# A change to a kernel

A Trainium2 kernel in Tile. Each change is traced through the code before it is run; then its result is given, and at the end why.

## The inputs

From the reference program:

~~~python
D_MODEL = 1024
BATCH = 1
SEQ = 2048
DEPTH = 1
GRID_W = 64
CTX_LEN = 256
D_MIX = D_MODEL
D_ATTN = D_MIX // 2
D_POOL = D_MIX - D_ATTN
MLA_HEADS = 4
QK_NOPE_DIM = 128
QK_ROPE_DIM = 64
QK_HEAD_DIM = QK_NOPE_DIM + QK_ROPE_DIM
V_HEAD_DIM = D_ATTN // MLA_HEADS
Q_LORA_RANK = 256
KV_LORA_RANK = 128
ROPE_AXIS_DIM = QK_ROPE_DIM // 2
ROPE_BASE = 10000.0
POOL_WINDOWS = (2, 4, 8, 16)
POOL_GROUPS = len(POOL_WINDOWS)
POOL_GROUP_DIM = D_POOL // POOL_GROUPS
Q_BLOCK = 128
NORM_EPS = 1e-6
OFF_CQ = 0
OFF_CKV = OFF_CQ + Q_LORA_RANK
OFF_KR = OFF_CKV + KV_LORA_RANK
OFF_GA = OFF_KR + QK_ROPE_DIM
OFF_PIN = OFF_GA + D_ATTN
OFF_GP = OFF_PIN + D_POOL
D_IN_PROJ = OFF_GP + D_POOL
kernel_name = "hymba_mla_pool_adaln_prefix"
_drawn_inputs = setup_inputs
def setup_inputs(seed: int = 0) -> dict:
    key = jax.random.key(seed)
    ks = jax.random.split(key, 20)
    f32 = jnp.float32
    nrm = lambda k, shape, s: jax.random.normal(k, shape, f32) * s
    return {
        "x": nrm(ks[0], (BATCH, SEQ, D_MODEL), 1.0),
        "c": nrm(ks[1], (BATCH, D_MODEL), 1.0),
        "ctx": nrm(ks[2], (BATCH, CTX_LEN, D_MODEL), 1.0),
        "c_ctx": nrm(ks[3], (D_MODEL,), 1.0),
        "w_mod": nrm(ks[4], (DEPTH, D_MODEL, 3 * D_MODEL), 0.5 * D_MODEL ** -0.5),
        "b_mod": nrm(ks[5], (DEPTH, 3 * D_MODEL), 0.02),
        "norm_g": 1.0 + nrm(ks[6], (DEPTH, D_MODEL), 0.1),
        "w_in": nrm(ks[7], (DEPTH, D_MODEL, D_IN_PROJ), D_MODEL ** -0.5),
        "q_lora_g": 1.0 + nrm(ks[8], (DEPTH, Q_LORA_RANK), 0.1),
        "w_uq": nrm(ks[9], (DEPTH, Q_LORA_RANK, MLA_HEADS * QK_HEAD_DIM), Q_LORA_RANK ** -0.5),
        "kv_lora_g": 1.0 + nrm(ks[10], (DEPTH, KV_LORA_RANK), 0.1),
        "w_ukv": nrm(ks[11], (DEPTH, KV_LORA_RANK, MLA_HEADS * (QK_NOPE_DIM + V_HEAD_DIM)), KV_LORA_RANK ** -0.5),
        "q_norm_g": 1.0 + nrm(ks[12], (DEPTH, QK_HEAD_DIM), 0.1),
        "k_norm_g": 1.0 + nrm(ks[13], (DEPTH, QK_HEAD_DIM), 0.1),
        "w_pool": nrm(ks[14], (DEPTH, POOL_GROUPS, POOL_GROUP_DIM, POOL_GROUP_DIM), POOL_GROUP_DIM ** -0.5),
        "pool_scale": 1.0 + nrm(ks[15], (DEPTH, D_POOL), 0.1),
        "w_out": nrm(ks[16], (DEPTH, D_MIX, D_MODEL), D_MIX ** -0.5),
    }
def setup_inputs(seed=0):
    import zlib
    import numpy as np
    out = dict(_drawn_inputs(seed))
    spreads = {}
    factors = {'ctx': 8.0,
     'c_ctx': 8.0,
     'b_mod': 5.518,
     'norm_g': 2.944,
     'q_lora_g': 8.0,
     'w_uq': 4.885,
     'kv_lora_g': 8.0,
     'q_norm_g': 8.0,
     'k_norm_g': 8.0,
     'pool_scale': 4.402}
    for name, (base, spread) in spreads.items():
        noise = np.random.default_rng([zlib.crc32(name.encode()), seed]).standard_normal(out[name].shape)
        drawn = base * np.exp(spread * noise) if base else spread * noise
        out[name] = __import__('jax').numpy.asarray(drawn.astype(out[name].dtype))
    for name, factor in factors.items():
        out[name] = (out[name] * factor).astype(out[name].dtype)
    return out
~~~

## The kernel

This version passes the check below. Parts that the changes do not touch are left out, as marked.

~~~python
from contextlib import ExitStack
import concourse.bass as bass
import concourse.tile as tile
from concourse import mybir
from concourse.masks import make_identity
from concourse._compat import with_exitstack
F32 = mybir.dt.float32
F32R = mybir.dt.float32r
AF = mybir.ActivationFunctionType
ALU = mybir.AluOpType
AX = mybir.AxisListType
# ... lines 12 to 17 stand in the diff
NTOK = 448
HB = 256
NKEY = L + S
NJ = NKEY // 128
EPS = 1e-6
SCALE = DQK ** -0.5
KW, VW = 768, 1152
CHUNKS = ((0, 512), (512, 512), (1024, 512), (1536, 512), (2048, 256))
G_A, G_PIN, G_P = 448, 960, 1472
@with_exitstack
def tile_hybrid_block(ctx: ExitStack, tc: tile.TileContext, x, c, cx, c_ctx, w_mod, b_mod, norm_g,
                      w_in, q_lora_g, w_uq, kv_lora_g, w_ukv, q_norm_g, k_norm_g, w_pool,
                      pool_scale, w_out, rope_t, edge_t, out):
    nc = tc.nc
    x, cx, out = x[0], cx[0], out[0]
    w_mod, w_in, w_uq, w_ukv, w_pool, w_out = (w[0] for w in (w_mod, w_in, w_uq, w_ukv, w_pool, w_out))
    b_mod, norm_g, q_lora_g, kv_lora_g = b_mod[0], norm_g[0], q_lora_g[0], kv_lora_g[0]
    q_norm_g, k_norm_g, pool_scale, c = q_norm_g[0], k_norm_g[0], pool_scale[0], c[0]
    cst = ctx.enter_context(tc.tile_pool(name="cst", bufs=1))
# ... lines 37 to 40 left out
    BUFS = {"W": 5, "B": 8, "M": 6, "T": 10, "U": 5}
    PBUFS = {"A": 5, "X": 2, "O": 1}
# ... lines 43 to 46 left out
    def st(tag, shape, dt=F32):
        return sb.tile([128] + list(shape), dt, tag=tag, bufs=BUFS[tag], name=nm(tag))
    def pt(tag, cols=512):
        return ps.tile([128, cols], F32, tag=tag, bufs=PBUFS[tag], name=nm("p" + tag))
    def small(n, tag):
        return sm.tile([128, n], F32, tag=tag, name=nm(tag))
    def split(src, hi, lo):
        nc.scalar.activation(out=hi, in_=src, func=AF.Copy)
        nc.vector.tensor_tensor(out=lo, in0=src, in1=hi.bitcast(F32), op=ALU.subtract)
    def rsqrt_mean(ssq, n, k, tag):
        t = small(k, tag + "m")
        nc.vector.tensor_scalar(out=t, in0=ssq, scalar1=1.0 / n, scalar2=EPS, op0=ALU.mult, op1=ALU.add)
# ... lines 59 to 61 left out
    kd = dr.tile([H, 3, 128, 3, KW], F32, name="kd")
    vd = dr.tile([H, 2, 128, 2, VW], F32, name="vd")
    qd = dr.tile([H, 128, S], F32, name="qd")
    qrd = dr.tile([2, 128, S], F32, name="qrd")
    gad = dr.tile([H, 128, S], F32, name="gad")
    brd = dr.tile([2, H, 128, S], F32, name="brd")
    gated = dr.tile([D], F32, name="gated")
    rvd = dr.tile([16, 512], F32, name="rvd")
    ident = cst.tile([128, 128], F32, name="ident")
    make_identity(nc, ident)
    nhalf = cst.tile([128, 8], F32, name="nhalf")
    nc.vector.memset(nhalf, -0.5)
# ... lines 74 to 85 stand in the diff
        col = cst.tile([128, n], F32, name=name)
        nc.vector.tensor_copy(out=col, in_=p[:, :n])
        return col
    ccol = to_cols((c, c_ctx), "ccol")
    sc = cst.tile([128, 16], F32, name="sc")
    nc.scalar.activation(out=sc, in_=ccol, func=AF.Silu)
    half_src = {"c": (cx, 0)}
    for i in range(8):
        half_src[i] = (x, i * HB)
    xt = {}
    def load_x(hf):
        src, t0 = half_src[hf]
# ... lines 98 to 180 stand in the diff
    for i, g in ((0, q_norm_g), (1, k_norm_g)):
        nc.sync.dma_start(out=gr[:, i, 0], in_=g[DN:].partition_broadcast(128))
        a, b = (gr[:, i, j].rearrange("p (a b c) -> p a b c", a=2, b=2) for j in range(2))
# ... lines 184 to 235 stand in the diff
                    nc.scalar.activation(out=junk[:, a:b], in_=u[:, a:b], func=AF.Square, accum_out=ssq[:, i:i + 1])
            rkv = rsqrt_mean(ssq[:, 1:2], 128, 1, "kv")
            nc.vector.tensor_scalar(out=u[:, 256:384], in0=u[:, 256:384], scalar1=rkv, scalar2=None, op0=ALU.mult)
            kr = sm.tile([128, DR], F32, tag="krp", bufs=2, name=nm("kr"))
            if is_c:
                nc.gpsimd.tensor_tensor(out=kr, in0=u[:, 384:448], in1=kg, op=ALU.mult)
            else:
                rq = rsqrt_mean(ssq[:, 0:1], QR, 1, "cq")
                nc.vector.tensor_scalar(out=u[:, 0:256], in0=u[:, 0:256], scalar1=rq, scalar2=None, op0=ALU.mult)
                kr2 = sm.tile([128, DR], F32, tag="krq", bufs=2, name=nm("kr2"))
                nc.gpsimd.tensor_tensor(out=kr, in0=u[:, 384:448], in1=tab[:, 2, :], op=ALU.mult)
                uv = u[:, 384:448].rearrange("p (a b c) -> p a b c", a=2, b=2)
                sv = tab[:, 3, :].rearrange("p (a b c) -> p a b c", a=2, b=2)
                kv2 = kr2.rearrange("p (a b c) -> p a b c", a=2, b=2)
                for b in range(2):
                    nc.gpsimd.tensor_tensor(out=kv2[:, :, b, :], in0=uv[:, :, 1 - b, :], in1=sv[:, :, b, :], op=ALU.mult)
                nc.gpsimd.tensor_tensor(out=kr, in0=kr, in1=kr2, op=ALU.add)
            yield
            first = 2 if is_c else 0
            tp = pt("X")
            for i in range(first, 3):
                nc.tensor.transpose(tp[:, i * 128:(i + 1) * 128], u[:, i * 128:(i + 1) * 128], ident)
            lh, ll = st("T", [3, 128], F32R), st("T", [3, 128], F32R)
            tv = tp[:, 0:384].rearrange("p (i n) -> p i n", i=3)
            split(tv[:, first:], lh[:, first:], ll[:, first:])
            yield
            kvp = [pt("A") for _ in range(2)]
            for b in range(2):
                for n, (a, w) in enumerate(((lh, 0), (lh, 1), (ll, 0))):
                    nc.tensor.matmul(kvp[b], lhsT=a[:, 2, :], rhs=ukv[w][b],
                                     start=(n == 0), stop=(n == 2))
            sk = small(H, "sk")
            vh, vl = st("T", [H, 128], F32R), st("T", [H, 128], F32R)
            kn = st("T", [H, 128])
            krs = st("U", [H, DR])
            for b in range(2):
                v4 = kvp[b].rearrange("p (h n) -> p h n", h=2)
                for i in range(2):
                    nc.scalar.activation(out=junk[:, 0:128], in_=v4[:, i, 0:128], func=AF.Square,
                                         accum_out=sk[:, 2 * b + i:2 * b + i + 1])
# ... lines 276 to 286 left out
            vt_, vsl = j // 9, slice((j % 9) * 128, (j % 9 + 1) * 128)
# ... lines 288 to 317 left out
            yield
            tp = pt("X")
            for h in range(H):
                nc.tensor.transpose(tp[:, h * 128:(h + 1) * 128], kn[:, h, :], ident)
            kh, kl = st("T", [H, 128], F32R), st("T", [H, 128], F32R)
            khf, tpf = kh.rearrange("p h n -> p (h n)"), kl.rearrange("p h n -> p (h n)")
            nc.scalar.activation(out=khf, in_=tp, func=AF.Identity, scale=gqk)
            nc.vector.scalar_tensor_tensor(out=tpf, in0=tp, scalar=gqk, in1=khf.bitcast(F32),
                                           op0=ALU.mult, op1=ALU.subtract)
            nc.sync.dma_start(out=kd[:, kt_, :, 0, ksl2].rearrange("h p n -> p h n"), in_=kh.bitcast(F32))
            nc.sync.dma_start(out=kd[:, kt_, :, 1, ksl2].rearrange("h p n -> p h n"), in_=kl.bitcast(F32))
            tp = pt("X")
            for i in range(2):
                nc.tensor.transpose(tp[:, i * 128:(i + 1) * 128],
                                    krs[:, 2 * i:2 * i + 2, :].rearrange("p h n -> p (h n)"), ident)
            rh, rl = st("U", [2, 128], F32R), st("U", [2, 128], F32R)
            split(tp[:, 0:256].rearrange("p (i n) -> p i n", i=2), rh, rl)
# ... lines 335 to 338 left out
            if is_c:
                return
            tp = pt("X")
            for h in range(H):
                nc.tensor.transpose(tp[:, h * 128:(h + 1) * 128], qs[:, h, 0:DN], ident)
            qo = st("T", [H, 128])
            nc.scalar.copy(out=qo.rearrange("p h n -> p (h n)"), in_=tp)
            nc.sync.dma_start(out=qd[:, :, t0:t0 + 128].rearrange("h p n -> p h n"), in_=qo)
            tp = pt("X")
            for i in range(2):
                nc.tensor.transpose(tp[:, i * 128:(i + 1) * 128],
                                    m1[:, 2 * i:2 * i + 2, :].rearrange("p h n -> p (h n)"), ident)
            qro = st("U", [2, 128])
            nc.vector.tensor_copy(out=qro, in_=tp[:, 0:256].rearrange("p (i n) -> p i n", i=2))
            nc.sync.dma_start(out=qrd[:, :, t0:t0 + 128].rearrange("h p n -> p h n"), in_=qro)
    pinc = cst.tile([128, H, 16], F32, name="pinc")
    nc.vector.memset(pinc, 0.0)
    gpc = cst.tile([128, H, 8], F32, name="gpc")
    nc.vector.memset(gpc, 0.0)
    def feat_mm(n, halves, got):
        if n + 1 < 48:
            load_w(n + 1)
        w = wq.pop(0)
        p = pt("A")
        for i, hf in enumerate(halves):
            hi, lo = hT[hf]
            m = 0
            for kt in range(KT):
                for a, b in ((0, hi), (0, lo), (1, hi)):
                    nc.tensor.matmul(p[:, i * HB:(i + 1) * HB], lhsT=w[:, a, kt, :], rhs=b[:, kt, :],
                                     start=(m == 0), stop=(m == 23))
                    m += 1
            if i == 0:
                yield
        got.append(p)
    def feat(b):
        halves = (2 * b, 2 * b + 1)
        t0 = b * 512
        last = t0 + 512 == S
        o0 = max(t0 - 8, 0)
        o1 = S if last else t0 + 504
        a, e = o0 - t0 + 16, o1 - t0 + 16
        for g in range(H):
            got = []
            pin = st("T", [536])
            nc.gpsimd.tensor_copy(out=pin[:, 0:16], in_=pinc[:, g, :])
            yield from feat_mm(b * 12 + g * 3, halves, got)
            nc.scalar.copy(out=pin[:, 16:528], in_=got.pop())
            if last:
# ... lines 388 to 395 left out
            for m in range(1, g + 2):
                lo_, hi_ = rng[m]
                nxt = st("T", [536])
                dl, dh = (1, 0) if m == 1 else (2 ** (m - 2), 2 ** (m - 2))
                nc.vector.tensor_tensor(out=nxt[:, lo_:hi_], in0=cur[:, lo_ - dl:hi_ - dl],
                                        in1=cur[:, lo_ + dh:hi_ + dh], op=ALU.add)
# ... lines 402 to 423 left out
            while n0 < e:
# ... lines 425 to 429 left out
                bo = st("T", [512])
                nc.vector.scalar_tensor_tensor(out=bo[:, 0:n1 - n0], in0=pp[:, 0:n1 - n0], scalar=psc[:, g:g + 1],
                                               in1=gp[:, n0 - 8:n1 - 8], op0=ALU.mult, op1=ALU.mult)
                nc.sync.dma_start(out=brd[1, g, :, t0 + n0 - 16:t0 + n1 - 16], in_=bo[:, 0:n1 - n0])
                n0 = n1
            yield
    def gate_row():
        acc = st("M", [D])
        for k in range(KT):
            yield
            wr = st("M", [D])
            nc.sync.dma_start(out=wr, in_=w_mod[k * 128:(k + 1) * 128, 2 * D:3 * D])
            if k == 0:
                nc.vector.tensor_scalar(out=acc, in0=wr, scalar1=sc[:, 0:1], scalar2=None, op0=ALU.mult)
            else:
                nc.vector.scalar_tensor_tensor(out=acc, in0=wr, scalar=sc[:, k:k + 1], in1=acc,
                                               op0=ALU.mult, op1=ALU.add)
        yield
        g = st("M", [D])
        bm = st("M", [D])
        nc.sync.dma_start(out=bm[0:1, :], in_=b_mod[2 * D:3 * D].unsqueeze(0))
        for n in range(2):
            p = pt("X")
            nc.tensor.matmul(p[0:1, :], lhsT=ones, rhs=acc[:, n * 512:(n + 1) * 512], start=True, stop=True)
            nc.vector.tensor_tensor(out=g[0:1, n * 512:(n + 1) * 512], in0=p[0:1, :],
                                    in1=bm[0:1, n * 512:(n + 1) * 512], op=ALU.add)
        nc.sync.dma_start(out=gated.unsqueeze(0), in_=g[0:1, :])
    def run(*gens):
        for g in gens:
            for _ in g:
                pass
    def side(items):
        for it in items:
            if callable(it):
                it()
# ... lines 465 to 485 stand in the diff
    K, V, qop = {}, {}, {}
    def load_k(h, tiles):
        for i in tiles:
            t = st("B", [3, KW], F32R)
            nc.sync.dma_start(out=t.bitcast(F32), in_=kd[h, i])
            K.setdefault(h, []).append(t)
    def load_v(h, tiles=(0, 1)):
        for i in tiles:
            t = st("B", [2, VW], F32R)
            nc.sync.dma_start(out=t.bitcast(F32), in_=vd[h, i])
            V.setdefault(h, []).append(t)
    qraw = {}
    def load_q(blk):
        h, qb = blk
        qn, qr = st("T", [512]), st("T", [512])
        rsl = slice(qb * 32, (qb + 1) * 32)
# ... lines 502 to 507 left out
        qraw[blk] = (qn, qr)
    def split_q(blk):
        h, qb = blk
        qn, qr = qraw.pop(blk)
        t = qslot[(h * 4 + qb) % 2]
        for a, raw in ((0, qn), (2, qr)):
            v = raw.rearrange("p (s n i r) -> p s i n r", s=2, n=4, i=2)
            tv = t.rearrange("p a (s i n r) -> p a s i n r", s=2, n=4, i=2)
            for s in range(2):
                split(v[:, s], tv[:, a, s], tv[:, a + 1, s])
# ... lines 518 to 524 stand in the diff
            i, o = divmod(c0, KW)
            n = min(w, KW - o)
            segs.append((i, o, n))
            c0, w = c0 + n, w - n
        return segs
    def scores(p, i):
        blk = blocks[p // 2]
        kt, q = K[blk[0]], qop[blk]
        q0 = (p % 2) * 256 + i * 128
        qs = slice(q0, q0 + 128)
        if i == 0:
            if p < 2:
                tbuf.append(st("W", [4, 2, NJ, 32]))
            TP[p] = tbuf[p % 2]
        mx = small(8, "mx")
        sp = []
        for n, (c0, w) in enumerate(CHUNKS):
            b = pt("A" if n < 4 else "X")
            s0 = 0
            for ki, o, sn in ksegs(c0, w):
                for m, (a, c) in enumerate(((0, 0), (0, 1), (1, 0), (2, 2), (3, 2))):
                    nc.tensor.matmul(b[:, s0:s0 + sn], lhsT=q[:, a, qs], rhs=kt[ki][:, c, o:o + sn],
                                     start=(m == 0), stop=(m == 4))
                s0 += sn
            nc.vector.reduce_max(mx[:, n:n + 1], b[:, :w], axis=AX.X)
            sp.append(b)
            if n < 4:
                yield
        ng = small(1, "nm")
# ... lines 554 to 559 stand in the diff
                                 accum_out=rs[:, n:n + 1])
            j0, j1 = c0 // 128, (c0 + w) // 128
            nc.vector.transpose(TP[p][:, :, i, j0:j1, :].rearrange("p q j b -> p j q b"),
                                e[:, :w].rearrange("p (j q b) -> p j q b", q=4, b=32))
        RS.setdefault(p // 2, []).append(rs)
        yield
    PT = {}
    def shuffle(p):
        src = TP.pop(p)
        if p < 2:
            pbuf.append(st("W", [4, 2, NJ, 32]))
# ... lines 571 to 591 stand in the diff
            if j2 == 0:
                halves(0)
                halves(1)
# ... lines 595 to 607 stand in the diff
        s4 = small(4, "s4")
        for i in range(4):
            nc.vector.reduce_sum(s4[:, i:i + 1], RS[n][i], axis=AX.X)
        nc.vector.reciprocal(out=s4, in_=s4)
        b = pt("X")
        nc.tensor.transpose(b[0:4, 0:128], s4, ident)
        rr = sm.tile([4, 128], F32, tag="rr", bufs=2, name=nm("rr"))
        nc.vector.tensor_copy(out=rr, in_=b[0:4, 0:128])
        nc.sync.dma_start(out=rvd[n].rearrange("(s n i r) -> s i n r", s=2, n=4, i=2)[0],
                          in_=rr[0:2].rearrange("i (n r) -> i n r", n=4))
        nc.sync.dma_start(out=rvd[n].rearrange("(s n i r) -> s i n r", s=2, n=4, i=2)[1],
                          in_=rr[2:4].rearrange("i (n r) -> i n r", n=4))
        rb = st("T", [512])
        nc.sync.dma_start(out=rb, in_=rvd[n].partition_broadcast(128))
        ga = st("T", [512])
        nc.sync.dma_start(out=ga, in_=gad[h, :, qb * 512:(qb + 1) * 512])
        nc.gpsimd.tensor_tensor(out=ga.rearrange("p (r n) -> p r n", n=16),
                                in0=ga.rearrange("p (r n) -> p r n", n=16),
                                in1=rb.rearrange("p (n r) -> p r n", n=16), op=ALU.mult)
        return ga
    def finish(n, gau):
        h, qb = blocks[n]
        br = st("T", [512])
        nc.vector.tensor_tensor(out=br.rearrange("p (r n) -> p r n", n=16),
                                in0=O.pop(n).rearrange("p (n r) -> p r n", n=16),
# ... lines 633 to 654 stand in the diff
        for p in range(NP):
            if p % 2 == 0 and p // 2 + 1 < len(blocks):
# ... lines 657 to 664 stand in the diff
                    if gc % 20 == 15 and p // 2 + 1 < len(blocks):
                        split_q(blocks[p // 2 + 1])
                    while done < (gc - LAG) * 9 / PER:
# ... lines 668 to 679 stand in the diff
        if b:
            run(prod(2 * b + 1))
            if b < 3:
                load_x(2 * b + 2)
# ... lines 684 to 689 stand in the diff
            if step == Q_AT:
                load_k(0, (2,))
                load_q(blocks[0])
                load_v(0, (1,))
                qw = st("W", [2, 4, 512], F32R)
                qslot.extend(qw[:, i] for i in range(2))
                split_q(blocks[0])
            if step >= ATT_AT:
                for _ in range(min(ATT_N, 10 - (step - ATT_AT) * ATT_N)):
                    next(at)
            step += 1
    for _ in at:
        pass
    out_weights()
    for _ in pg:
        pass
    gb = st("M", [D])
    nc.sync.dma_start(out=gb, in_=gated.partition_broadcast(128))
    for t2 in range(8):
        t0 = t2 * HB
        br = st("B", [8, HB])
# ... lines 711 to 731 stand in the diff
        'w_ukv', 'q_norm_g', 'k_norm_g', 'w_pool', 'pool_scale', 'w_out']
_TABS = ('rope_t', 'edge_t')
def _shape_tables():
    import numpy as np
    row = np.repeat(np.arange(S // 64, dtype=np.float32), 64)
    colp = np.tile(np.arange(64, dtype=np.float32), S // 64)
    inv = np.float32(10000.0) ** (-np.arange(16, dtype=np.float32) / np.float32(16))
    ar, ak = row[:, None] * inv, colp[:, None] * inv
# ... lines 740 to 743 left out
    rope = np.stack([cos, sin], axis=1).reshape(16, 128, 2, DR)
    edge = np.ones((4, 16), np.float32)
# ... lines 746 to 751 left out
def kernel(**inputs):
# ... lines 753 to 755 left out
    from concourse import mybir as _mybir
    from concourse.bass_utils import run_bass_kernel_spmd as _run
# ... lines 758 to 761 left out
    for name, a in vals:
        arrays[f"in_{name}_dram"] = a
        args.append(nc.dram_tensor(f"in_{name}_dram", a.shape, _mybir.dt.from_np(a.dtype), kind="ExternalInput").ap())
    args.append(nc.dram_tensor("out_0_dram", (1, S, D), F32, kind="ExternalOutput").ap())
# ... lines 766 to 769 left out
~~~

## The check

Each version is built for the chip and then run in the instruction-level simulator with its race detector on. The run must end, and the outputs must be finite and agree with the reference within bounds. A version can fail by a data race, a semaphore race, a deadlock, NaN or inf, wrong values, a read of memory that it has not written, or a refusal by the build. The simulator fills memory that was never written with NaN and refuses most reads of bytes that still belong to an earlier tile. Tile gives a tile its slot at its first write; tiles of one tag take their slots in the order in which the code first writes them, while other ready work may be reordered; a deadlock over slots is found when the kernel is built. The race detector takes semaphore waits and drains, with what follows from them, as order. Queue order serves between TensorE's matmuls and transposes, except in the row-tile case below; on another engine it does not order a compute instruction's write after an earlier compute instruction's read, whatever the distance. It also counts as data races, when nothing orders them, two engines on one PSUM bank and 32-partition quadrant, reads included; two matmuls from different row tiles of one tiling mode into one bank and quadrant; and two Pool instructions in which different Q7 cores both read or both write the same 16 partitions, the cores being counted from each operand's start partition. A wait on an engine's compute instruction covers its earlier compute instructions. Most reads of SBUF or PSUM bytes last written under another tensor's name are refused, padding included.

## Change 1, to the kernel above

~~~diff
--- before.py
+++ after.py
@@ -12,6 +12,8 @@
 S, L, D = 2048, 256, 1024
 KT = D // 128
 H = 4
+KPS = (6, 8, 8, 8)
+MOD_ACT = (0, 1)
 DN, DR, DV = 128, 64, 128
 DQK = DN + DR
 QR = 256
@@ -74,12 +76,21 @@
     junk = cst.tile([128, D], mybir.dt.bfloat16, name="junk")
     ones = cst.tile([128, 1], F32, name="ones")
     nc.vector.memset(ones, 1.0)
+    queue = []
+    def load(out, in_):
+        d = nc.sync.dma_start(out=out, in_=in_)
+        if queue:
+            if queue[-1] is not None:
+                tc.add_manual_dep(d.ins, queue[-1].name, mybir.DependencyInfo(
+                    mybir.DependencyClass.NoSync, mybir.DependencyReason.DATA), reason="order of the first loads")
+            queue.append(d.ins)
+    queue.append(None)
     def to_cols(vecs, name):
         rows = st("T", [128])
         n = 0
         for v in vecs:
             k = v.shape[0] // 128
-            nc.sync.dma_start(out=rows[n:n + k, :], in_=v.rearrange("(a b) -> a b", b=128))
+            load(out=rows[n:n + k, :], in_=v.rearrange("(a b) -> a b", b=128))
             n += k
         p = pt("X")
         nc.tensor.transpose(p[:, :n], rows[0:n, :], ident[0:n, 0:n])
@@ -98,83 +109,154 @@
         t = st("B", [2, D])
         xt[hf] = t
         for k in range(2):
-            nc.sync.dma_start(out=t[:, k], in_=src[t0 + k * 128:t0 + (k + 1) * 128, :])
+            load(out=t[:, k], in_=src[t0 + k * 128:t0 + (k + 1) * 128, :])
             ssq = small(1, "xs")
             nc.scalar.activation(out=junk, in_=t[:, k], func=AF.Square, accum_out=ssq)
             r = rsqrt_mean(ssq, D, 1, "x")
             nc.vector.tensor_scalar(out=t[:, k], in0=t[:, k], scalar1=r, scalar2=None, op0=ALU.mult)
-    scv = sc.rearrange("p (s k) -> p k s", k=KT)
-    mcols = []
-    for part in (1, 0):
-        mp = [pt("A") for _ in range(2)]
-        for k2 in range(KT // 2):
-            wr = st("B", [2, D])
-            nc.sync.dma_start(out=wr, in_=w_mod[k2 * 256:(k2 + 1) * 256, part * D:(part + 1) * D].rearrange("(k p) n -> p k n", p=128))
-            for kk in range(2):
-                k = 2 * k2 + kk
-                for n in range(2):
-                    nc.tensor.matmul(mp[n][0:2, :], lhsT=scv[:, k, :], rhs=wr[:, kk, n * 512:(n + 1) * 512],
-                                     start=(k == 0), stop=(k == KT - 1))
-        if part:
-            load_x(0)
-        mrow = st("M", [D])
-        nc.scalar.copy(out=mrow[0:2, 0:512], in_=mp[0][0:2, :])
-        nc.vector.tensor_copy(out=mrow[0:2, 512:1024], in_=mp[1][0:2, :])
-        mc = pt("X")
-        mcv = mc[:, 0:16].rearrange("p (k s) -> p k s", s=2)
-        for k in range(KT):
-            nc.tensor.transpose(mcv[:, k, :], mrow[0:2, k * 128:(k + 1) * 128], ident[0:2, 0:2])
-        if part:
-            col = to_cols((norm_g, b_mod, q_lora_g, kv_lora_g, q_norm_g[0:128], k_norm_g[0:128], pool_scale), "col")
-            normc, bmc = col[:, 0:8], col[:, 8:32]
-            qlc, kvlc, psc = col[:, 32:34], col[:, 34:35], col[:, 37:41]
-        modc = cst.tile([128, KT, 2], F32, name=f"modc{part}")
-        nc.vector.tensor_tensor(out=modc, in0=mcv, in1=bmc[:, part * 8:part * 8 + 8].unsqueeze(2).broadcast_to([128, KT, 2]),
-                                op=ALU.add)
-        mcols.append(modc)
-    ac, shc = cst.tile([128, KT, 2], F32, name="ac"), mcols[1]
-    nc.vector.scalar_tensor_tensor(out=ac, in0=mcols[0], scalar=1.0, in1=normc.unsqueeze(2).broadcast_to([128, KT, 2]),
-                                   op0=ALU.add, op1=ALU.mult)
     FORDER = [(f, g) for g in range(H) for f in (G_PIN, G_P, G_A)]
     wq = []
     def load_w(n):
         f, g = FORDER[n % 12]
         raw = st("M", [KT, 128])
-        nc.sync.dma_start(out=raw, in_=w_in[:, f + g * 128:f + (g + 1) * 128].rearrange("(k p) n -> p k n", p=128))
+        load(out=raw, in_=w_in[:, f + g * 128:f + (g + 1) * 128].rearrange("(k p) n -> p k n", p=128))
         w = st("B", [2, KT, 128], F32R)
         split(raw, w[:, 0], w[:, 1])
         wq.append(w)
-    load_w(0)
-    load_x(1)
     wth = [st("B", [2304], F32R) for _ in range(2)]
     wtl = st("W", [4608], F32R)
     wtok = [[w[:, 0:1792].rearrange("p (k n) -> p k n", k=4) for w in wth],
             [wtl[:, i * 1792:(i + 1) * 1792].rearrange("p (k n) -> p k n", k=4) for i in range(2)]]
     ukv = [[w[:, 1792:2304] for w in wth], [wtl[:, 3584 + i * 512:4096 + i * 512] for i in range(2)]]
-    for kk in range(4):
+    def load_wtok(kk):
         raw = st("M", [2, NTOK])
-        nc.sync.dma_start(out=raw, in_=w_in[kk * 256:(kk + 1) * 256, 0:NTOK].rearrange("(k p) n -> p k n", p=128))
+        load(out=raw, in_=w_in[kk * 256:(kk + 1) * 256, 0:NTOK].rearrange("(k p) n -> p k n", p=128))
         k0 = kk % 2 * 2
         split(raw, wtok[0][kk // 2][:, k0:k0 + 2, :], wtok[1][kk // 2][:, k0:k0 + 2, :])
+    scv = sc.rearrange("p (s k) -> p k s", k=KT)
+    modc = cst.tile([128, 4, 4, 2], F32, name="modc")
+    ac, shc = cst.tile([128, KT, 2], F32, name="ac"), cst.tile([128, KT, 2], F32, name="shc")
+    accx = st("B", [4, 512])
+    hT = {}
+    for hf in range(2):
+        hw = st("W", [2, KT, HB], F32R)
+        hT[hf] = (hw[:, 0], hw[:, 1])
+    def mod_cols(b, s):
+        sl = slice(2 * b, 2 * b + 2)
+        nc.vector.scalar_tensor_tensor(out=ac[:, sl, s], in0=modc[:, b, 0:2, s], scalar=1.0, in1=normc[:, sl],
+                                       op0=ALU.add, op1=ALU.mult)
+        nc.vector.tensor_copy(out=shc[:, sl, s], in_=modc[:, b, 2:4, s])
+    def produce(t, hf, k2):
+        si = 1 if hf == "c" else 0
+        hi, lo = hT[hf]
+        p = pt("X")
+        pv = p.rearrange("p (k n) -> p k n", k=2)
+        for kk in range(2):
+            for k in range(2):
+                kt = k2 * 2 + kk
+                nc.tensor.transpose(pv[:, kk, k * 128:(k + 1) * 128], t[:, k, kt * 128:(kt + 1) * 128], ident)
+        h = st("T", [2, HB])
+        for kk in range(2):
+            kt = k2 * 2 + kk
+            if kk in MOD_ACT:
+                nc.scalar.activation(out=h[:, kk, :], in_=pv[:, kk, :], func=AF.Identity,
+                                     scale=ac[:, kt, si:si + 1], bias=shc[:, kt, si:si + 1])
+            else:
+                nc.vector.tensor_scalar(out=h[:, kk, :], in0=pv[:, kk, :], scalar1=ac[:, kt, si:si + 1],
+                                        scalar2=shc[:, kt, si:si + 1], op0=ALU.mult, op1=ALU.add)
+        split(h, hi[:, k2 * 2:k2 * 2 + 2, :], lo[:, k2 * 2:k2 * 2 + 2, :])
+    def tok_mm(p, hf, k, kts):
+        hi, lo = hT[hf]
+        c0 = QR if hf == "c" else 0
+        for kt in kts:
+            wh, wl = (w[kt // 4][:, kt % 4, c0:NTOK] for w in wtok)
+            for n, (a, b) in enumerate(((hi, wh), (hi, wl), (lo, wh))):
+                nc.tensor.matmul(p[:, c0:NTOK], lhsT=a[:, kt, k * 128:(k + 1) * 128], rhs=b,
+                                 start=(kt == 0 and n == 0), stop=(kt == KT - 1 and n == 2))
+    tokp = {}
+    for b in range(4):
+        wm = st("W", [KT, 2, 256])
+        src = w_mod[:, 0:2 * D].rearrange("(k p) (s n) -> p k s n", p=128, s=2)[:, :, :, b * 256:(b + 1) * 256]
+        for k2 in range(KT // 2):
+            for s_ in range(2):
+                load(out=wm[:, 2 * k2:2 * k2 + 2, s_], in_=src[:, 2 * k2:2 * k2 + 2, 1 - s_])
+        wmf = wm.rearrange("p k s n -> p k (s n)")
+        if b == 0:
+            load_x(0)
+            col = to_cols((norm_g, b_mod[0:2 * D]), "col")
+            normc, bmc = col[:, 0:8], col[:, 8:24]
+        load_wtok(b)
+        if b == 0:
+            load_x(1)
+        if b == 1:
+            col = to_cols((q_lora_g, kv_lora_g, q_norm_g[0:128], k_norm_g[0:128], pool_scale), "col2")
+            qlc, kvlc, psc = col[:, 0:2], col[:, 2:3], col[:, 5:9]
+        KP = KPS[b]
+        mp = pt("O")
+        for k in range(KP):
+            nc.tensor.matmul(mp[0:2, :], lhsT=scv[:, k, :], rhs=wmf[:, k, :], start=(k == 0), stop=(k == KT - 1))
+        if KP < KT:
+            acc = st("T", [512])
+            for k in range(KP, KT):
+                for eng, o, s in ((nc.vector, acc, 0), (nc.gpsimd, accx[:, b, :], 1)):
+                    if k == KP:
+                        eng.tensor_scalar(out=o, in0=wmf[:, k, :], scalar1=scv[:, k, s:s + 1], scalar2=None, op0=ALU.mult)
+                    else:
+                        eng.scalar_tensor_tensor(out=o, in0=wmf[:, k, :], scalar=scv[:, k, s:s + 1], in1=o,
+                                                 op0=ALU.mult, op1=ALU.add)
+            nc.tensor.matmul(mp[0:1, :], lhsT=ones, rhs=acc, start=False, stop=True)
+        mrow = st("T", [512])
+        nc.scalar.copy(out=mrow[0:2, :], in_=mp[0:2, :])
+        mc = pt("X")
+        mcv = mc[:, 0:8].rearrange("p (k s) -> p k s", s=2)
+        for i in range(4):
+            nc.tensor.transpose(mcv[:, i, :], mrow[0:2, i * 128:(i + 1) * 128], ident[0:2, 0:2])
+        for i, o in ((0, 8), (1, 0)):
+            nc.vector.tensor_tensor(out=modc[:, b, 2 * i:2 * i + 2, :], in0=mcv[:, 2 * i:2 * i + 2, :],
+                                    in1=bmc[:, o + 2 * b:o + 2 * b + 2].unsqueeze(2).broadcast_to([128, 2, 2]), op=ALU.add)
+        mod_cols(b, 0)
+        for hf in range(2):
+            produce(xt[hf], hf, b)
+            for k in range(2):
+                if b == 0:
+                    tokp[hf, k] = pt("A")
+                tok_mm(tokp[hf, k], hf, k, (2 * b, 2 * b + 1))
+    xt.clear()
+    def ctx_cols():
+        for b in range(4):
+            if KPS[b] < KT:
+                p = pt("O")
+                nc.tensor.matmul(p[0:1, :], lhsT=ones, rhs=accx[:, b, :], start=True, stop=True)
+                row = st("T", [512])
+                nc.scalar.copy(out=row[0:1, :], in_=p[0:1, :])
+                mc = pt("X")
+                for i in range(4):
+                    nc.tensor.transpose(mc[:, i:i + 1], row[0:1, i * 128:(i + 1) * 128], ident[0:1, 0:1])
+                nc.vector.tensor_tensor(out=modc[:, b, :, 1], in0=mc[:, 0:4], in1=modc[:, b, :, 1], op=ALU.add)
+            mod_cols(b, 1)
+            yield
+    load_w(0)
     uw_ = st("W", [4608], F32R)
     uq = [uw_[:, i * 1536:(i + 1) * 1536].rearrange("p (k n) -> p k n", k=2) for i in range(2)]
     wp_ = st("M", [2, H, 128], F32R)
     wph, wpl = wp_[:, 0], wp_[:, 1]
-    raw = st("M", [H, 128])
-    nc.sync.dma_start(out=raw, in_=w_pool.rearrange("g c d -> c g d"))
-    split(raw, wph, wpl)
-    raw = st("M", [H * 256])
-    nc.sync.dma_start(out=raw, in_=w_ukv)
-    nc.vector.tensor_scalar(out=raw, in0=raw, scalar1=kvlc, scalar2=None, op0=ALU.mult)
-    for i in range(2):
-        split(raw[:, i * 512:(i + 1) * 512], ukv[0][i], ukv[1][i])
-    for k in range(2):
-        raw = st("M", [H * DQK])
-        nc.sync.dma_start(out=raw, in_=w_uq[k * 128:(k + 1) * 128, :])
-        nc.vector.tensor_scalar(out=raw, in0=raw, scalar1=qlc[:, k:k + 1], scalar2=None, op0=ALU.mult)
-        split(raw, uq[0][:, k, :], uq[1][:, k, :])
+    def load_rest():
+        raw = st("M", [H * 256])
+        load(out=raw, in_=w_ukv)
+        nc.vector.tensor_scalar(out=raw, in0=raw, scalar1=kvlc, scalar2=None, op0=ALU.mult)
+        for i in range(2):
+            split(raw[:, i * 512:(i + 1) * 512], ukv[0][i], ukv[1][i])
+        for k in range(2):
+            raw = st("M", [H * DQK])
+            load(out=raw, in_=w_uq[k * 128:(k + 1) * 128, :])
+            nc.vector.tensor_scalar(out=raw, in0=raw, scalar1=qlc[:, k:k + 1], scalar2=None, op0=ALU.mult)
+            split(raw, uq[0][:, k, :], uq[1][:, k, :])
+        raw = st("M", [H, 128])
+        load(out=raw, in_=w_pool.rearrange("g c d -> c g d"))
+        split(raw, wph, wpl)
+    load_rest()
     gqk = cst.tile([128, 1], F32, name="gqk")
-    nc.vector.tensor_tensor(out=gqk, in0=col[:, 35:36], in1=col[:, 36:37], op=ALU.mult)
+    nc.vector.tensor_tensor(out=gqk, in0=col[:, 3:4], in1=col[:, 4:5], op=ALU.mult)
     edge = cst.tile([128, 4, 16], F32, name="edge")
     nc.sync.dma_start(out=edge, in_=edge_t.partition_broadcast(128))
     gr = cst.tile([128, 2, 2, DR], F32, name="gr")
@@ -184,52 +266,34 @@
         for j in range(2):
             nc.vector.tensor_copy(out=b[:, :, j], in_=a[:, :, 1 - j])
     kg = gr[:, 1, 0]
-    hT = {}
     def prod(hf):
         if hf not in xt:
             load_x(hf)
         t = xt.pop(hf)
-        si = 1 if hf == "c" else 0
         hw = st("W", [2, KT, HB], F32R)
-        hi, lo = hw[:, 0], hw[:, 1]
-        hT[hf] = (hi, lo)
+        hT[hf] = (hw[:, 0], hw[:, 1])
         for k2 in range(KT // 2):
-            p = pt("X")
-            pv = p.rearrange("p (k n) -> p k n", k=2)
-            for kk in range(2):
-                for k in range(2):
-                    kt = k2 * 2 + kk
-                    nc.tensor.transpose(pv[:, kk, k * 128:(k + 1) * 128], t[:, k, kt * 128:(kt + 1) * 128], ident)
-            h = st("T", [2, HB])
-            for kk in range(2):
-                kt = k2 * 2 + kk
-                nc.vector.tensor_scalar(out=h[:, kk, :], in0=pv[:, kk, :], scalar1=ac[:, kt, si:si + 1],
-                                        scalar2=shc[:, kt, si:si + 1], op0=ALU.mult, op1=ALU.add)
-            split(h, hi[:, k2 * 2:k2 * 2 + 2, :], lo[:, k2 * 2:k2 * 2 + 2, :])
+            produce(t, hf, k2)
             yield
     def tok(hf, k):
-        hi, lo = hT[hf]
         is_c = hf == "c"
         c0 = QR if is_c else 0
-        if not is_c:
-            cs = st("U", [2, DR])
-            nc.sync.dma_start(out=cs, in_=rope_t[hf * 2 + k])
-            tab = st("U", [4, DR])
-            nc.gpsimd.tensor_tensor(out=tab.rearrange("p (a b) d -> p a b d", a=2), in0=gr,
-                                    in1=cs.unsqueeze(1).broadcast_to([128, 2, 2, DR]), op=ALU.mult)
         if True:
             j = k if is_c else 2 + hf * 2 + k
             t0 = 0 if is_c else hf * HB + k * 128
-            ksl = slice(k * 128, (k + 1) * 128)
-            p = pt("A")
-            n = 0
-            for kt in range(KT):
-                wh, wl = (w[kt // 4][:, kt % 4, c0:NTOK] for w in wtok)
-                for a, b in ((hi, wh), (hi, wl), (lo, wh)):
-                    nc.tensor.matmul(p[:, c0:NTOK], lhsT=a[:, kt, ksl], rhs=b, start=(n == 0), stop=(n == 23))
-                    n += 1
+            p = tokp.pop((hf, k), None)
+            if p is None:
+                p = pt("A")
+                tok_mm(p, hf, k, range(KT))
             u = st("T", [NTOK])
             nc.scalar.copy(out=u[:, c0:NTOK], in_=p[:, c0:NTOK])
+            yield
+            if not is_c:
+                cs = st("U", [2, DR])
+                nc.sync.dma_start(out=cs, in_=rope_t[hf * 2 + k])
+                tab = st("U", [4, DR])
+                nc.gpsimd.tensor_tensor(out=tab.rearrange("p (a b) d -> p a b d", a=2), in0=gr,
+                                        in1=cs.unsqueeze(1).broadcast_to([128, 2, 2, DR]), op=ALU.mult)
             ssq = small(3, "us")
             for i, (a, b) in enumerate(((0, 256), (256, 384), (384, 448))):
                 if i or not is_c:
@@ -465,21 +529,27 @@
                 yield
             else:
                 yield from it()
-    AT = (0, 1, 3, 5)
     KV_AT, Q_AT, ATT_AT, ATT_N = 76, 84, 88, 2
+    AT = (0, 0, 1, 3, 5)
     TOK_AT = dict(zip([(hf, k) for hf in (0, 1, "c", 2, 3, 4, 5, 6, 7) for k in range(2)],
-                      (0, 4, 8, 12, 16, 20, 25, 30, 35, 40, 48, 52, 56, 60, 66, 70, 74, 78)))
-    PROD_AT = {"c": (4, 2), 2: (20, 1), 4: (40, 2), 6: (56, 2)}
+                      (0, 3, 6, 9, 14, 18, 25, 30, 35, 40, 48, 52, 56, 60, 66, 70, 74, 78)))
+    X_AT = {1: "c", 12: 2}
+    PROD_AT = {"c": (5, 2), 2: (19, 1), 4: (40, 2), 6: (56, 2)}
     GATE_AT = (30, 2)
     plan = {}
     for key, s0 in TOK_AT.items():
         g = tok(*key)
+        if key in tokp:
+            next(g)
         for d in AT:
             plan.setdefault(s0 + d, []).insert(0, g)
     for hf, (s0, d) in PROD_AT.items():
         g = prod(hf)
         for i in range(4):
             plan.setdefault(s0 + d * i, []).append(g)
+    g = ctx_cols()
+    for i in range(5):
+        plan.setdefault(i, []).append(g)
     g = gate_row()
     for i in range(10):
         plan.setdefault(GATE_AT[0] + GATE_AT[1] * i, []).append(g)
@@ -518,7 +588,10 @@
         qop[blk] = t
     qslot, tbuf, pbuf = [], [], []
     blocks = [(h, qb) for h in range(H) for qb in range(4)]
+    NP = 2 * len(blocks)
     TP, RS = {}, {}
+    def flat(t):
+        return t.rearrange("p a b c d -> p (a b c d)")
     def ksegs(c0, w):
         segs = []
         while w:
@@ -554,6 +627,13 @@
         nc.vector.reduce_max(ng, mx[:, 0:5], axis=AX.X)
         nc.vector.tensor_scalar(out=ng, in0=ng, scalar1=-SCALE, scalar2=None, op0=ALU.mult)
         rs = small(5, f"rs{p % 2}{i}")
+        if p == NP - 1:
+            for n, (c0, w) in enumerate(CHUNKS):
+                nc.scalar.activation(out=flat(TP[p])[:, i * NKEY + c0:i * NKEY + c0 + w], in_=sp[n][:, :w], func=AF.Exp,
+                                     bias=ng, scale=SCALE, accum_out=rs[:, n:n + 1])
+            RS.setdefault(p // 2, []).append(rs)
+            yield
+            return
         for n, (c0, w) in enumerate(CHUNKS):
             e = st("T", [512])
             nc.scalar.activation(out=e[:, :w], in_=sp[n][:, :w], func=AF.Exp, bias=ng, scale=SCALE,
@@ -571,21 +651,46 @@
         dst = pbuf[p % 2]
         for iq in range(4):
             for jq in range(4):
-                nc.sync.dma_start(out=dst[32 * jq:32 * jq + 32, iq], in_=src[32 * iq:32 * iq + 32, jq])
+                last = nc.sync.dma_start(out=dst[32 * jq:32 * jq + 32, iq], in_=src[32 * iq:32 * iq + 32, jq])
         PT[p] = dst
+        return last.ins
     O = {}
+    def pv_mm(p, o, j2, t):
+        h = blocks[p // 2][0]
+        for jj in range(2):
+            j = 2 * j2 + jj
+            v = V[h][j // 9]
+            vsl = slice((j % 9) * 128, (j % 9 + 1) * 128)
+            for m, (a, c) in enumerate(((0, 0), (1, 0), (0, 1))):
+                nc.tensor.matmul(o, lhsT=v[:, a, vsl], rhs=t[:, c, jj], start=(j == 0 and m == 0),
+                                 stop=(j == NJ - 1 and m == 2))
+    def out_bank(p):
+        if p // 2 not in O:
+            O[p // 2] = pt("O")
+        return O[p // 2][:, (p % 2) * 256:(p % 2) * 256 + 256]
+    def pv_last(p):
+        o = out_bank(p)
+        e = flat(TP.pop(p))
+        for j2 in range(NJ // 2):
+            b = pt("A")
+            bv = b.rearrange("p (j q i b) -> p j q i b", j=2, q=4, i=2)
+            for jj in range(2):
+                for i in range(2):
+                    j0 = i * NKEY + (2 * j2 + jj) * 128
+                    nc.tensor.transpose(bv[:, jj, :, i, :], e[:, j0:j0 + 128], ident)
+            t = st("M", [2, 2, 8, 32], F32R)
+            split(b.rearrange("p (j x b) -> p j x b", j=2, x=8), t[:, 0], t[:, 1])
+            pv_mm(p, o, j2, t)
+            yield
     def pv(p):
-        blk = blocks[p // 2]
-        if p % 2 == 0:
-            O[p // 2] = pt("O")
-        o = O[p // 2][:, (p % 2) * 256:(p % 2) * 256 + 256]
+        o = out_bank(p)
         src = PT.pop(p).rearrange("p q i j b -> p (q i) j b")
         ts = []
         def halves(j2):
             t = st("M", [2, 2, 8, 32], F32R)
             s2 = src[:, :, 2 * j2:2 * j2 + 2, :].rearrange("p x j b -> p j x b")
             nc.scalar.activation(out=t[:, 0], in_=s2, func=AF.Copy)
-            eng = nc.vector if j2 == 4 else nc.gpsimd
+            eng = nc.vector if j2 == 4 or (p == NP - 2 and j2 % 2) else nc.gpsimd
             eng.tensor_tensor(out=t[:, 1], in0=s2, in1=t[:, 0].bitcast(F32), op=ALU.subtract)
             ts.append(t)
         for j2 in range(NJ // 2):
@@ -595,13 +700,7 @@
             if j2 + 2 < NJ // 2:
                 halves(j2 + 2)
             t = ts.pop(0)
-            for jj in range(2):
-                j = 2 * j2 + jj
-                v = V[blk[0]][j // 9]
-                vsl = slice((j % 9) * 128, (j % 9 + 1) * 128)
-                for m, (a, c) in enumerate(((0, 0), (1, 0), (0, 1))):
-                    nc.tensor.matmul(o, lhsT=v[:, a, vsl], rhs=t[:, c, jj], start=(j == 0 and m == 0),
-                                     stop=(j == NJ - 1 and m == 2))
+            pv_mm(p, o, j2, t)
             yield
     def norm(n):
         h, qb = blocks[n]
@@ -633,22 +732,29 @@
                                 in1=gau.rearrange("p (r n) -> p r n", n=16), op=ALU.mult)
         nc.sync.dma_start(out=brd[0, h, :, qb * 512:(qb + 1) * 512], in_=br)
     wo = []
+    wraw = []
+    def load_wo(k2):
+        raw = st("B", [2, D])
+        nc.sync.dma_start(out=raw, in_=w_out[k2 * 256:(k2 + 1) * 256, :].rearrange("(k p) n -> p k n", p=128))
+        wraw.append(raw)
     def out_weights():
-        for k2 in range(4):
-            raw = st("B", [2, D])
-            nc.sync.dma_start(out=raw, in_=w_out[k2 * 256:(k2 + 1) * 256, :].rearrange("(k p) n -> p k n", p=128))
+        for raw in wraw:
             w = st("W", [2, 2, D], F32R)
             split(raw, w[:, 0], w[:, 1])
             wo.append(w)
-    NP = 2 * len(blocks)
     def pv_all():
-        for p in range(NP):
+        for p in range(NP - 2):
             if p % 2:
                 gau = norm(p // 2)
             yield from pv(p)
             if p % 2:
                 finish(p // 2, gau)
+        gau = norm(NP // 2 - 1)
+        yield from pv_last(NP - 1)
+        yield from pv(NP - 2)
+        finish(NP // 2 - 1, gau)
     LAG, PER = 22, 10
+    K_PF, WO_PF = (3, 4, 5), (28, 29, 30)
     pg = pv_all()
     def attn():
         done = 0
@@ -657,8 +763,6 @@
                 load_q(blocks[p // 2 + 1])
             gc = p * PER
             h = p // 8 + 1
-            if h < H and p % 8 in (4, 5, 6):
-                load_k(h, (p % 8 - 4,))
             for i in range(2):
                 for _ in scores(p, i):
                     gc += 1
@@ -668,12 +772,19 @@
                         next(pg)
                         done += 1
                     yield
-            shuffle(p)
-            if h < H and p % 8 == 7:
-                load_v(h)
-    run(prod(0), prod(1))
-    load_x("c")
-    load_x(2)
+            if p == NP - 1:
+                load_wo(3)
+                return
+            with tc.issue_after(shuffle(p)):
+                if h < H and p % 8 in K_PF:
+                    load_k(h, (K_PF.index(p % 8),))
+                if h < H and p % 8 == 7:
+                    load_v(h, (0,))
+                if 0 < p and p % 8 == 0:
+                    load_v(p // 8, (1,))
+                if p in WO_PF:
+                    load_wo(WO_PF.index(p))
+    queue.clear()
     at = attn()
     step = 0
     for b in range(4):
@@ -684,6 +795,8 @@
         for _ in feat(b):
             for g in plan.pop(step, ()):
                 next(g, None)
+            if step in X_AT:
+                load_x(X_AT[step])
             if step == KV_AT:
                 load_k(0, (0, 1))
                 load_v(0, (0,))
@@ -711,21 +824,25 @@
         nc.sync.dma_start(out=br, in_=brd[:, :, :, t0:t0 + HB].rearrange("a h p n -> p (a h) n"))
         bh, bl = st("B", [8, HB], F32R), st("B", [8, HB], F32R)
         split(br, bh, bl)
+        bank = {}
+        for ks in [range(8)] if t2 else [(2 * i, 2 * i + 1) for i in range(4)]:
+            for k in range(2):
+                for n in range(2):
+                    if (k, n) not in bank:
+                        bank[k, n] = pt("A")
+                    for kt in ks:
+                        w = wo[kt // 2]
+                        for m, (a, c) in enumerate(((bh, 0), (bh, 1), (bl, 0))):
+                            nc.tensor.matmul(bank[k, n], lhsT=a[:, kt, k * 128:(k + 1) * 128],
+                                             rhs=w[:, c, kt % 2, n * 512:(n + 1) * 512],
+                                             start=(kt == 0 and m == 0), stop=(kt == 7 and m == 2))
         for k in range(2):
             xr = st("M", [D])
             nc.sync.dma_start(out=xr, in_=x[t0 + k * 128:t0 + (k + 1) * 128, :])
-            ksl = slice(k * 128, (k + 1) * 128)
             for n in range(2):
                 nsl = slice(n * 512, (n + 1) * 512)
-                b = pt("A")
-                m = 0
-                for kt in range(8):
-                    w = wo[kt // 2]
-                    for a, c in ((bh, 0), (bh, 1), (bl, 0)):
-                        nc.tensor.matmul(b, lhsT=a[:, kt, ksl], rhs=w[:, c, kt % 2, nsl], start=(m == 0), stop=(m == 23))
-                        m += 1
                 o = st("T", [512])
-                nc.vector.tensor_tensor(out=o, in0=b, in1=gb[:, nsl], op=ALU.mult)
+                nc.vector.tensor_tensor(out=o, in0=bank[k, n], in1=gb[:, nsl], op=ALU.mult)
                 nc.gpsimd.tensor_tensor(out=xr[:, nsl], in0=o, in1=xr[:, nsl], op=ALU.add)
             nc.sync.dma_start(out=out[t0 + k * 128:t0 + (k + 1) * 128, :], in_=xr)
 _INS = ['x', 'c', 'ctx', 'c_ctx', 'w_mod', 'b_mod', 'norm_g', 'w_in', 'q_lora_g', 'w_uq', 'kv_lora_g',
~~~

### Trace

1. Hunks in order.
 - Constants `KPS`, `MOD_ACT`.
 - `load()` chains the first SP loads with NoSync edges, and `to_cols` and `load_x` use it.
 - Modulation is rebuilt in four column blocks `b`: `wm` (tag W), `mp` (O), `acc` and `mrow` (T), `accx` (B), `modc`, `ac`, `shc`. `produce` and `tok_mm` are interleaved, with partial sums held in four A banks (`tokp`).
 - `load_rest`, and `col2` with new column numbers.
 - `tok` gains a yield. `AT`, `TOK_AT`, `X_AT`, `PROD_AT` and `ctx_cols` form the new plan.
 - The last score pair stores exp untransposed, `pv_last` transposes it on TensorE, and `pv_mm` and `out_bank` are factored out.
 - `load_wo` prefetches into B, and K/V loads move under `issue_after`.
 - The output loop holds four A banks.

2. Column layout of the modulation. `1 - s_` puts the scale part in `wm[..., 0]` and shift in `wm[..., 1]`, so the 512 columns are 256 scale, then 256 shift. The transposes give `mcv` 0,1 scale and 2,3 shift. Bias offsets are `(0, 8), (1, 0)`: `bmc` is `col[:, 8:24]`, whose columns 8..15 are b_mod's second thousand, the scale. At b=3 they are 14,15 and 6,7. `mod_cols` reads `modc[:, b, 0:2]` as scale. The layout agrees.

3. Is the split sum for b=0 complete? KP=6: matmuls k=0..5 write rows 0 and 1, the first with `start`. k=6,7 go to `acc` on VectorE for c and to `accx[:, 0, :]` on GpSimd for c_ctx. `matmul(mp[0:1, :], lhsT=ones, rhs=acc, start=False, stop=True)` adds to row 0, whose bits are set. The Trainium skill's PSUM page says inactive partitions of a written quadrant keep their data, so row 1 survives as the partial sum. No matmul with `stop` writes row 1 here, and that page says `last_mm` has no observable effect on hardware. For b=1..3 KP=8, so `acc` and `accx` are untouched, and `ctx_cols` skips those rows by `KPS[b] < KT`. At b=0 it adds the ones product to `modc[:, 0, :, 1]`, already holding partial plus bias. All GpSimd operands are SBUF and start at partition 0, so no core crosses partitions.

4. `col2` rows: 2+1+1+1+4 = 9. `qlc` is 0:2, `kvlc` 2:3, q_norm 3, k_norm 4, `psc` 5:9. `gqk` reads 3 and 4 from the reassigned `col`. Agreed.

5. Are `tok_mm`'s operands written first? In block b it reads kt = 2b, 2b+1. `load_wtok(b)` writes rows 256b on, which are those kt, and `produce(.., b)` writes those slices of hi and lo. Start is at kt=0, stop at kt=7, and each of the four groups has its own bank, so no `start` clears another. `ukv` is filled in `load_rest` before any `kvp`.

6. W slots, 5. First writes: wm0, wtl, hT0, hT1, wm1; wm2 takes wm0's slot and wm3 wm1's, both released by earlier readers. `uw_` takes wm2's, and `prod("c")` takes the fifth. `prod(2)` at step 19 needs a slot: tok(c,1) starts at 18 and issues its matmuls, the last readers of hT["c"], in its first `next`. It closes.

7. B slots, 8. Prologue: x0, wth0, x1, accx, wth1, then w0. xc enters at step 1, after x0 and x1 were last read. In attention, K[h] is 3 and V[h] 2; K of the next head at p%8 = 3,4,5 makes 8, given that the previous V is gone. pv(7) ends at done=72, reached when (gc-22)*0.9 exceeds 71, gc=101 or so, in p=10, before the load at p=11. At p%8=7 the old K has been read. `load_wo` at 28..30 brings 5+3=8, and the fourth comes after the last scores.

8. PSUM A, 5 banks: `tokp` holds four. Does `feat_mm` starve? `if key in tokp: next(g)` copies each bank to `u` while the plan is built, before `feat`. It closes.

9. T slots, 10. Four `u` tiles are now alive early. Step 0: u×4, lh, ll, pin, and `row` of `ctx_cols`. Step 1, fourth stage of tok(0,0): u×3, lh, ll, vh, vl, kn = 8, plus what `feat` and the query part hold. Step 3: tok(0,1) goes first, then tok(0,0) ends: u×2, lh, ll, kn, kh, kl = 7 plus feat. Lines 276-317 and 402-423 are left out, so the total cannot be formed. The printed tiles stay below ten, with two spare at the tightest point. No overflow is shown.

10. Stage counts: `tok` shows one added yield and `AT` one added entry. For pre-advanced generators the surplus `next(g, None)` does nothing. `ctx_cols` has four yields and finishes column writes at step 3, before `prod("c")` at 5.

11. The `load` chain: every edge ties a load to the previous one in code order, the order in which slots are also taken, and `queue.clear()` precedes the feat loop. wm2's load waits for readers that need only earlier loads. The argument order `(d.ins, queue[-1].name)` is read as the newer depending on the older. Under that reading there is no cycle.

12. Last pair. For p=31 exp writes `i*NKEY + c0`, filling 2×2304 = 4608 floats, the whole `[4,2,18,32]` tile. `pv_last` transposes 128 keys into `bv[:, jj, :, i, :]`, giving x=(q,i) and query q*32+b, which is what the shuffle produced. Pulls from `pg` inside `attn` end at (320-22)*0.9 = 268.2, so 269, and pairs 0..29 supply 270. `norm(15)` therefore runs after all four `RS[15]` entries exist.

13. Shared O bank: `pv_last` finishes columns 256..511, then pv(30)'s `start` clears bits of the whole bank. The PSUM page says bits are cleared, not data, and the earlier group adds nothing further, so its sums stand.

14. `out_weights` wants four W slots before the remaining `pg` work. Freed by code already issued: qw, tbuf[0], and pbuf[1], whose last reads are the halves of pair 29, issued by j2=6. The fourth waits for pv_last or pv(30). Neither needs another W slot nor `wo`, and ready work may be reordered past the blocked split, so no cycle closes. Before, three were also free: qw and both tbufs.

15. Output loop: four A banks of five, one group each, with `start` only at kt=0, m=0 even in the split t2=0 order. `xr` and `o` are written before being read.

16. Weighing: no certain fault is found. The riskiest new feature is the row-1 partial sum in `mp` under the `mp[0:1]` accumulation, closed by the add back in `ctx_cols`. The remaining doubt is the T-slot count, which partly rests on lines left out. The forecast is a pass.

Verdict before the run: it passes the check (chance of passing: 70 in 100).

### Result

The version was refused by the build.

~~~text
ValueError: I-170: Engine Pool is invalid for TensorScalarPtr instruction. Must be DVE. A scalar_tensor_tensor runs only on the Vector engine (DVE), and the compiler refuses the program. Use nc.vector.scalar_tensor_tensor
  line 884, in kernel: tile_hybrid_block(tc, *args)
  line 205, in tile_hybrid_block: eng.scalar_tensor_tensor(out=o, in0=wmf[:, k, :], scalar=scv[:, k, s:s + 1], in1=o,
~~~

## Trying a fix

No step of the trace asks which engine may run each operation. The build stops at line 205, `eng.scalar_tensor_tensor(out=o, ...)`, called from line 884: Pool is invalid there and the Vector engine is required. Change 1 put `(nc.gpsimd, accx[:, b, :], 1)` into the loop. With `KPS[0] = 6`, k=6 takes the `tensor_scalar` branch on both engines, and tracing passed it. At k=7 the VectorE row is followed by the GpSimd row, which is the refused call. A repair that keeps both k=6 and k=7 in this loop has to compute `wmf * scv + accx` on a legal engine. A Pool multiply and add would also need a temporary tile and its slot; naming `nc.vector` needs none, and leaves the GpSimd start of `accx` alone. The other printed `scalar_tensor_tensor` calls already name `nc.vector`.

~~~diff
--- before.py
+++ after.py
@@ -203,6 +203,6 @@
                         eng.tensor_scalar(out=o, in0=wmf[:, k, :], scalar1=scv[:, k, s:s + 1], scalar2=None, op0=ALU.mult)
                     else:
-                        eng.scalar_tensor_tensor(out=o, in0=wmf[:, k, :], scalar=scv[:, k, s:s + 1], in1=o,
-                                                 op0=ALU.mult, op1=ALU.add)
+                        nc.vector.scalar_tensor_tensor(out=o, in0=wmf[:, k, :], scalar=scv[:, k, s:s + 1], in1=o,
+                                                       op0=ALU.mult, op1=ALU.add)
             nc.tensor.matmul(mp[0:1, :], lhsT=ones, rhs=acc, start=False, stop=True)
         mrow = st("T", [512])
~~~

The refused operation now has the required engine for both sums, with the same operands and arithmetic. Tile orders the VectorE update of `accx[:, 0, :]` after the GpSimd product, and `ctx_cols` after both. No tile or PSUM bank is added. What remains is what the early stop hid: the T-slot total, which rests partly on left-out lines, the unfinished row 1 of `mp`, and the GpSimd `tensor_scalar` if a later stage judges it. A pass is more likely than not. Chance of passing: 77 in 100.

The patched version passed the check.

The run confirms that the refusal is gone, and the check found no second fault behind it; the patched version was not run on a chip. The patch cures the fault. It gives up GpSimd's share of the c_ctx sum at k=7, which VectorE now adds after GpSimd's product. The try says that a Pool multiply and add "would also need a temporary tile and its slot". That is not so: `accx[:, 1, :]` is unused with `KPS[1]` at 8 and could hold the product.

## Why change 1 failed

The deciding rule comes from the build: a `scalar_tensor_tensor` is accepted on the Vector engine alone. Before the change nothing here could break it. The scale and shift sums were formed wholly by TensorE matmuls over all eight k, and each printed `scalar_tensor_tensor` named `nc.vector` outright, so no engine variable could carry one to Pool.

On a chip. The build refuses this version, so no program exists and nothing reaches a chip.

The trace in hindsight. Step 3 went wrong. It followed the sum through `accx[:, 0, :]` "on GpSimd" and closed with "All GpSimd operands are SBUF and start at partition 0, so no core crosses partitions." It tested memory and partitions but never asked whether each instruction is legal on Pool. Step 16 then named the row-1 partial sum as the riskiest feature and found no certain fault; the patched version keeps that partial sum and passed.

Step 9 is also loose: it says the printed tiles stay below ten with two spare, from a count of eight that leaves out the tiles of `feat`, although it admits that the total cannot be formed. The pass shows no deadlock over those slots, but does not prove that count. Step 3's add-back in `ctx_cols` omits nothing numerically and runs on TensorE, ScalarE and VectorE; the refused instruction is the earlier one that forms `accx[:, 0, :]`.

To carry over. When a change drives one loop body through an engine variable, expand it for each engine and check that each instruction is legal there: by the message, `scalar_tensor_tensor` is refused on Pool.
